# A change to a kernel

A Trainium2 kernel in raw Bass. Each change is traced through the code before it is run; then its result is given, and at the end why.

## The inputs

From the reference program:

~~~python
D_MODEL = 1024
BATCH = 1
SEQ = 512
DEPTH = 2
N_META = 16
NORM_EPS = 1e-6
SSM_D_INNER = 2 * D_MODEL
SSM_HEAD_DIM = 64
SSM_HEADS = SSM_D_INNER // SSM_HEAD_DIM
SSM_GROUPS = 4
SSM_HEADS_PER_GROUP = SSM_HEADS // SSM_GROUPS
SSM_STATE = 128
SSM_CONV = 4
SSM_CHUNK = 256
SSM_CONV_DIM = SSM_D_INNER + 2 * SSM_GROUPS * SSM_STATE
SSM_IN_DIM = SSM_D_INNER + SSM_CONV_DIM + SSM_HEADS
SB_HEAD_DIM = 64
SB_HEADS = D_MODEL // SB_HEAD_DIM
SB_WIDTH = SB_HEADS * SB_HEAD_DIM
SB_Q_BLOCK = 128
D_FF = 256 * ((8 * D_MODEL // 3 + 255) // 256)
FFN_CONV = 3
HEAD_DIM = 64
FOX_HEADS = 8
RET_HEADS = 8
FOX_WIDTH = FOX_HEADS * HEAD_DIM
RET_WIDTH = RET_HEADS * HEAD_DIM
EVEN_MIX_WIDTH = FOX_WIDTH + RET_WIDTH
FOX_Q_BLOCK = 128
RET_CHUNK = 128
EVEN_SIZES = (FOX_WIDTH, FOX_WIDTH, FOX_WIDTH, FOX_HEADS, RET_WIDTH, RET_WIDTH, RET_WIDTH, EVEN_MIX_WIDTH)
EVEN_IN = sum(EVEN_SIZES)
EVEN_SPLITS = tuple(int(v) for v in np.cumsum(EVEN_SIZES)[:-1])
NSA_HEADS = 16
def setup_inputs(seed=0):
    out = dict(first_inputs(seed))
    for name, value in second_inputs(seed + 1).items():
        if name != "x":
            out[name + "_2"] = value
    return out
def setup_inputs(seed=0):
    import zlib
    import numpy as np
    out = dict(_drawn_inputs(seed))
    spreads = {}
    factors = {'kv_norm': 4.857,
     'sb_norm': 8.0,
     'ffn_norm': 2.926,
     'ffn_conv_b': 2.876,
     'even_b_f_2': 42.352,
     'even_gn_g_2': 2.894,
     'odd_norm_g_2': 3.478,
     'odd_b_gate_2': 7.019,
     'odd_pe_k_2': 8.0,
     'odd_pe_v_2': 3.523}
    for name, (base, spread) in spreads.items():
        noise = np.random.default_rng([zlib.crc32(name.encode()), seed]).standard_normal(out[name].shape)
        drawn = base * np.exp(spread * noise) if base else spread * noise
        out[name] = jnp.asarray(drawn.astype(out[name].dtype))
    for name, factor in factors.items():
        out[name] = (out[name] * factor).astype(out[name].dtype)
    return out
~~~

## The kernel

This version passes the check below. Parts that the changes do not touch are left out, as marked.

~~~python
from contextlib import ExitStack
import numpy as np
import concourse.bass as bass
from concourse import mybir
F32 = mybir.dt.float32
ACT = mybir.ActivationFunctionType
ALU = mybir.AluOpType
AX = mybir.AxisListType
P = 128
D = 1024
KD = D // P
META = 16
S = 512
L = META + S
LH = L // 2
SKIP = META - 2
L1 = L - SKIP
# ... lines 18 to 21 left out
GROUPS = 4
# ... lines 23 to 30 left out
DH = 64
# ... lines 32 to 37 left out
R = 4
SLOT = 2048
PIECES = 4
DK = FT // 2
FIRST = 3
WEIGHT_GAIN = {"sbv": "kv_norm", "sbk": "kv_norm", "sbq": "sb_norm"}
def layout(fields):
    at, out = 0, {}
# ... lines 46 to 63 left out
def ssd_order():
    def projections(g):
        return [("B", g, 0), ("C", g, 0)] + [("x", g, j) for j in range(4)]
    def through(g, tiles):
        out = [("carry", g, 0)]
        then = [("z", g + 1, 0), ("bt", g + 1, 0)] if g + 1 < GROUPS else []
# ... lines 70 to 76 left out
        return out + then + [("pair", g, HPG // 2 - 1)]
# ... lines 78 to 119 left out
STREAM = [("ssd", len(SSD_UNITS)), ("ffn0a", 11), ("down0a", 8), ("ffn0b", 11), ("down0b", 8),
          ("sbv", 4), ("sbk", 4), ("sbq", 4), ("wo", 4),
          ("ffn1a", 11), ("down1a", 8), ("ffn1b", 11), ("down1b", 8),
          ("ev_qf", 2), ("ev_kf", 2), ("ev_vf", 2), ("ev_qr", 2), ("ev_kr", 2), ("ev_vr", 2),
          ("ev_z", 4), ("eout", 4),
# ... lines 125 to 131 stand in the diff
         ("od_q", 8), ("od_g", 1), ("od_kc", 2), ("od_vc", 2), ("od_ks", 2), ("od_kw", 2),
         ("od_vs", 4), ("od_vw", 4), ("od_z", 6), ("ck", 2), ("cv", 2), ("oout", 8)]
SPLIT_RUNS = [("ssd", "od_z"), ("oout", "oout")]
SBU = 3 * SBH // 2
SBW = 1360
# ... lines 137 to 146 left out
    at, out = 0, {}
# ... lines 148 to 154 left out
H0 = {}
N0 = {}
_run, _n, _m = None, 0, 0
for _stage, _units in STREAM:
# ... lines 159 to 161 left out
    if _run is not None:
        RUN_OF[_stage], H0[_stage] = _run, _n
# ... lines 164 to 169 left out
def build(nc, x_in, stream, down, params_in, tables_in, out):
    ctx = ExitStack()
    with ctx:
# ... lines 173 to 182 left out
        def sem(name):
            if name not in sems:
                sems[name] = ctx.enter_context(nc.semaphore(name))
            return sems[name]
        ring, ring_at = sb_at("ring", [P, R, SLOT])
        par = sb("par", [P, N_PARAMS])
        hT = sb("hT", [P, KD, L])
        uT, uT_at = sb_at("uT", [P, KD, L])
        sq = sb("sq", [P, 2, L])
        sd = sb("sd", [P, L])
        rstd = sd
        ARENA = 30864
        HS = 2
        HRING = ARENA - HS * SLOT
        UH = HRING - KD * L
        arena, arena_at = sb_at("arena", [P, ARENA])
# ... lines 199 to 202 left out
        PD = ctx.enter_context(nc.psum_tensor("PD", [P, 2, BANK], F32))
# ... lines 204 to 222 left out
        round_over("ring", ring_at, HS * SLOT, HS * SLOT)
        round_over("uT", uT_at, 0, KD * L)
# ... lines 225 to 229 left out
        def r32(ap, first=None):
            for at, cols, t in rounded[ap.tensor.name]:
                if at == first or first is None and at <= ap.offset < at + cols:
# ... lines 233 to 236 left out
        uh = arena[:, UH:UH + KD * L].rearrange("p (k l) -> p k l", k=KD)
        uhs = uh[:, :, 0:S]
# ... lines 239 to 242 left out
        def raw_slot(n):
            return ring[:, n % HS, :]
        def rest_slot(n):
            return ring[:, HS + n % HS, :]
        def high_slot(n):
            return arena[:, HRING + n % HS * SLOT:HRING + (n % HS + 1) * SLOT]
        GAINED = H0["sbv"], H0["sbq"] + 4
# ... lines 250 to 260 left out
        def first_column(width):
            return BANK - (width + 2) // 4 * 2 if width > BANK else 0
# ... lines 263 to 265 left out
        PD_flat = PD[:, :, :].rearrange("p a b -> p (a b)")
        def ssd_tile(M):
            return (PS[0], PS[1], PD_flat)[M % 3]
# ... lines 269 to 273 left out
        w_ready = [sem(f"w_ready{r}") for r in range(R)]
        raw_ready = [sem(f"raw_ready{r}") for r in range(HS)]
# ... lines 276 to 302 left out
        def signal(eng, *what):
            eng.drain()
            for s in what:
                eng.sem_inc(s, 1)
# ... lines 307 to 349 left out
        sbm = carve([("kT", 8, L), ("qT", 8, L), ("v", 5, D), ("W", 2, SBW), ("A", 2, SBW), ("SP", 2, SBW),
# ... lines 351 to 416 left out
        def _(sp):
            def load_stage(stage, n, first_unit=0):
# ... lines 419 to 422 left out
                def load(it, r, first):
                    if in_run:
                        h = H0[stage] + r
                        slot, ready = raw_slot(h), raw_ready[h % HS]
                        if run_start and first and r < HS:
                            sp.wait_ge(ps_full, M0[stage])
                        elif not first or h >= HS:
                            done, value = rest_done(h - 2)
                            sp.wait_ge(done, value if first else it * R + value)
                    else:
                        n_ = nth_plain(stage, r)
                        slot, ready = ring[:, n_ % R, :], w_ready[n_ % R]
# ... lines 435 to 437 left out
                        elif stage == "ck":
                            done, value = rest_done(H0["od_z"] + 2 + r)
# ... lines 440 to 444 left out
                        elif n_ >= R:
                            sp.wait_ge(ps_full, used_up(U0[stage] + r - R))
                    sp.dma_start(slot[:, 0:width],
                                 src[bass.ds(it * R + src0 + r, 1), :, :].rearrange("a p n -> (a p) n")
                                 ).then_inc(ready, 16)
# ... lines 450 to 453 left out
                for r in range(first_unit, min(R, n)):
                    load(0, r, True)
                full = n // R
                if full > 1:
                    with sp.Fori(1, full) as it:
                        for r in range(R):
                            load(it, r, False)
                if full:
                    for r in range(n % R):
# ... lines 463 to 472 left out
            for stage, n in STREAM:
# ... lines 474 to 494 left out
                if stage == "od_vw":
                    load_stage("od_z", 1)
                    sp.wait_ge(sem("pad2"), 1)
                    for which, (raw, moved) in enumerate((("kc", 1), ("vc", 1), ("ks", 0), ("kw", 0))):
                        sp.wait_ge(sem("odk_full"), 2 * which + 2)
                        for gg in range(NG):
                            src = odr[raw][DH * (gg % 2):DH * (gg % 2) + DH, gg // 2, :]
                            if moved:
                                dst = od["A2"][:, which, gg, :, :].rearrange("p j c -> p (j c)")
                                w = CB + 2
                                sp.dma_start(dst[0:DH, :], src).then_inc(sem("dup"), 16)
                                sp.dma_start(dst[DH:P, 0:15 * w], src[:, w:16 * w]).then_inc(sem("dup"), 16)
                                sp.dma_start(dst[DH:P, 15 * w:15 * w + CB], src[:, 1:1 + CB]).then_inc(sem("dup"), 16)
                            else:
                                dst = od["ksd" if raw == "ks" else "kwd"][:, gg, :]
                                sp.dma_start(dst[0:DH, :], src).then_inc(sem("dup"), 16)
                                sp.dma_start(dst[DH:P, :], src).then_inc(sem("dup"), 16)
# ... lines 512 to 521 left out
        def _(pe):
# ... lines 523 to 527 left out
            def stats(name, width, tokens=False):
                pc = PC[:, :, :].rearrange("p a b -> p (a b)")
                v0 = first_column(width)
# ... lines 531 to 547 left out
            def project(stage, it, per, j, r, k_n, mcol, moving, high=None, ready=None, within=None, tile=None):
                if tile is None:
                    tile = ssd_tile(j) if stage == "ssd" else tile_of(stage, j)
                width = moving.shape[2]
                v0 = first_column(width)
                cut = lambda w: w[:, 0:k_n * (DK * P if k_n == DK else SLOT) // k_n].rearrange("p (k m) -> p k m", k=k_n)
                w = cut(rest_slot(H0[stage] + r) if high is not None else ring[:, slot_of(stage, r), :])
                for k in range(k_n):
                    if within and k == k_n - 1:
                        within()
                    if ready:
                        pe.wait_ge(ready[0], (ready[1][k] if isinstance(ready[1], list) else ready[1] + k) + 1)
                    for a, b in pieces(width):
                        out_, first, last_ = tile[:, v0 + a:v0 + b], k == 0, k == k_n - 1
                        if high is None:
                            last = mm(out_, w[:, k, mcol:mcol + P], moving[:, k, a:b], start=first, stop=last_)
                        else:
                            wh = cut(high_slot(H0[stage] + r))
                            last = three(out_, w[:, k, mcol:mcol + P], wh[:, k, mcol:mcol + P], moving[:, k, a:b],
                                         high[:, k, a:b], first, last_)
                return last
            def unit_ready(stage, it, r):
                if stage in RUN_OF:
                    done, value = rest_done(H0[stage] + r)
# ... lines 572 to 582 stand in the diff
                                within if new else None).then_inc(ps_full, 1)
            HALVES = [(0, LH), (LH, L)]
            Bs, Btok, S_ = ssd["Bs"], ssd["Btok"], ssd["S"]
            w_dt = prm("w_dt").rearrange("p (k m) -> p k m", k=KD)
            def sel(g, e):
                h = HPG * g + e
# ... lines 589 to 594 left out
            def pe_step(what, g, j):
                M = SSD_M.get((what, g, j))
                t = ssd_tile(M) if M is not None else None
                if M is not None and what not in ("B", "C", "x", "z", "s"):
# ... lines 599 to 612 left out
                elif what in ("B", "C", "x", "z"):
# ... lines 614 to 618 left out
                    project("ssd", 0, 1, M, unit, KD, mcol, uT, uh, first).then_inc(ps_full, 1)
                elif what == "s":
# ... lines 621 to 623 left out
                    project("ssd", 0, 1, M, unit, 4, P * (j % 4), x_of(g), y_high(g),
# ... lines 625 to 678 left out
                elif what == "pair":
                    pe.wait_ge(sem("m0_full"), g + 1)
                    pe.wait_ge(sem("state_full"), 4 * g + 4)
                    heads = [(2 * j + i, t[DH * i:DH * i + DH, :], slice(DH * (2 * j + i), DH * (2 * j + i) + DH)) for i in range(2)]
# ... lines 683 to 706 left out
            def ffn_pe(i):
                n = ffn_width(i)
                for half, part in enumerate("ab"):
                    if half == 0:
                        project_units(f"ffn{i}{part}", range(FIRST), uT[:, :, 0:n], uh[:, :, 0:n],
                                      (u_full, U_BASE[f"ffn{i}"]), lambda: stats(f"ffn{i}", n))
                        project_units(f"ffn{i}{part}", range(FIRST, DK), ul2[:, :, 0:n], uh2[:, :, 0:n],
                                      (sem("n_full"), 8 * i))
                    else:
                        project_units(f"ffn{i}{part}", DK, ul2[:, :, 0:n], uh2[:, :, 0:n])
                    stage = f"down{i}{part}"
                    acts_ready = (sem("act_full"), DK * (2 * i + half))
                    def body(it, count):
                        for r in range(count):
                            unit_ready(stage, it, r)
                            acquire(pe, stage, it, R, r)
                            project(stage, it, R, r, r, DK, 0, *(ffn[x][:, :, META - SKIP if i else 0:n] for x in ("act", "acth")),
# ... lines 724 to 726 left out
            def tokens_major(stage, n_units, moving, high, tokens):
                for r in range(n_units):
                    unit_ready(stage, 0, r)
                    w = rest_slot(H0[stage] + r).rearrange("p (k m) -> p k m", k=KD)
                    for t, at in enumerate(range(0, tokens, P)):
# ... lines 732 to 734 left out
                        wh = high_slot(H0[stage] + r).rearrange("p (k m) -> p k m", k=KD)
                        for k in range(KD):
                            u_, uh_ = (x[:, k, at:at + P] for x in (moving, high))
# ... lines 738 to 740 left out
            project_units("sbv", 4, uT, uh, (u_full, U_BASE["sb"]), lambda: stats("sb", L))
            project_units("sbk", 4, uT, uh)
            pe.wait_ge(sem("vT_full"), 1)
            for t, at in enumerate(range(0, L, P)):
                n = min(P, L - at)
                acquire(pe, "vt", 0, 2, t)
# ... lines 747 to 754 stand in the diff
                if u >= 3:
                    pe.wait_ge(sem("w_exp"), 2 * (u - 3) + 2)
                def part(e, a, key, n, q0, q1, start):
                    rows = slice(DH * e, DH * e + DH)
                    mm(sb_z(u, e)[0:n, a:a + q1 - q0], sbm["kT"][rows, j, key:key + n], sbm["qT"][rows, j, q0:q1],
                       start=start, stop=True, skip_group_check=not start)
                def hide(e, a, q0, q1):
                    return mm(sb_z(u, e)[:, a:a + q1 - q0], ident_b[:, :], hidden_b[:, q0:q1], start=False, stop=True,
                              skip_group_check=True)
                if u % 3 == 0:
                    for e in range(2):
                        part(e, 0, 2 * P, P, 2 * P, L, True)
                    for e in range(2):
                        part(e, 272, 3 * P, P, 3 * P, L, False)
                    for e in range(2):
                        hide(e, 416, 0, META)
                    for e in range(2):
                        part(e, 416, S, META, S, L, False)
                    for e in range(2):
                        hide(e, 0, 0, P)
                        hide(e, 272, 0, P).then_inc(sem("z_full"), 1)
                elif u % 3 == 1:
                    for e in range(2):
                        part(e, 0, P, P, P, L, True)
                    for e in range(2):
                        part(e, 400, 0, P, 0, META, False)
                    for e in range(2):
                        hide(e, 0, 0, P)
                        hide(e, 400, 0, META).then_inc(sem("z_full"), 1)
                else:
                    for e in range(2):
                        part(e, 0, 0, P, META, L, True)
                    for e in range(2):
                        hide(e, 0, META, P).then_inc(sem("z_full"), 1)
            def sb_sums(u):
                def add(e, a, w, rhs):
                    return mm(sb_z(u, e)[:, a:a + rhs.shape[1]], w, rhs, start=False, stop=True, skip_group_check=True)
                for e in range(2):
                    pe.wait_ge(sem("sp_full2"), 2 * u + e + 1)
                    add(e, 0, neg_tri, sbm["SP"][:, e, sb_zone(u)])
                for e in range(2):
                    if u % 3 == 0:
                        pe.wait_ge(sem("later"), 4 * (u // 3) + e + 1)
                        add(e, 400, neg_ones, sbm["SP"][:, e, 416:432])
                        last = add(e, 128, neg_ones, sbm["U"][:, e, 0:144])
                    elif u % 3 == 1:
                        last = add(e, 128, neg_ones, sbm["U"][:, e, 144:416])
                    else:
                        pe.wait_ge(sem("later"), 4 * (u // 3) + e + 3)
                        last = add(e, 112, neg_ones, sbm["U"][:, e, 416:816])
                    last.then_inc(sem("c_full"), 1)
            def sb_outputs(u):
# ... lines 807 to 811 left out
                for n, (q0, a, i, k) in enumerate(parts):
                    q1 = META if q0 == 0 else L
                    for e in range(2):
                        if n == 0:
                            pe.wait_ge(sem("w_exp"), 2 * u + e + 1)
                        at = sb_zone(u).start + a
                        last = mm(sb_out(j)[DH * e:DH * e + DH, q0:q1], sbm["v"][0:k, i, (2 * j + e) * DH:(2 * j + e + 1) * DH],
                                  sbm["W"][0:k, e, at:at + q1 - q0], start=q0 == 2 * P or q0 == 0, stop=True,
# ... lines 820 to 827 stand in the diff
                    sb_scores(u + 2)
                if u:
                    sb_outputs(u - 1)
            sb_outputs(SBU - 1)
            project_units("wo", 4, ol[:, :, SKIP:], oh[:, :, SKIP:], (sem("oT_full"), 0))
            ffn_pe(1)
# ... lines 834 to 840 left out
            for x in "fr":
                project_units(f"ev_q{x}", 2, uv, uhs, (u_full, U_BASE["even"]) if x == "f" else None,
                              (lambda: stats("even", S, True)) if x == "f" else None)
                project_units(f"ev_k{x}", 2, uv, uhs)
# ... lines 845 to 847 left out
            project_units("ev_z", 3, uv, uhs)
            def late_gate(stage, m):
                if m == 0:
                    unit_ready(stage, 0, 3)
                project(stage, 0, 2 * R, 6 + m, 3, KD, m * P, uv, uhs, tile=PD[:, m, :]).then_inc(sem("late_z"), 1)
            def mix_scores(n):
# ... lines 854 to 863 left out
                for m, (a, at, w) in enumerate(mix_parts(n)):
                    for e in range(2):
                        rows = slice(DH * e, DH * e + DH)
# ... lines 867 to 885 left out
            def fox_outputs(n):
# ... lines 887 to 892 left out
                for a, at, w in mix_parts(n):
                    for b in range(a + 1):
                        for e in range(2):
                            last = mm(PD[DH * e:DH * e + DH, 0, a * P:(a + 1) * P],
                                      ev["vf"][:, b, (2 * t + e) * DH:(2 * t + e + 1) * DH],
# ... lines 898 to 901 left out
            def ret_outputs(n):
# ... lines 903 to 906 left out
                for i, at, w in mix_parts(n):
                    for e in range(2):
                        last = mm(PD[DH * e:DH * e + DH, 1, i * P:S], ev["vr"][:, i, (2 * t + e) * DH:(2 * t + e + 1) * DH],
# ... lines 910 to 936 left out
            project_units("eout", 4, yl, yh, (sem("y_full"), [2 * k if k < 4 else 2 * k - 7 for k in range(KD)]))
            project_units("od_q", 4, uv, uhs, (u_full, U_BASE["odd"]), lambda: stats("odd", S, True))
# ... lines 939 to 946 left out
            for x in ("kc", "vc", "ks", "kw"):
                project_units(f"od_{x}", 1, uv, uhs)
            tokens_major("od_vs", 1, uv, uhs, S)
            tokens_major("od_vw", 1, uv, uhs, S)
            project_units("od_z", 3, uv, uhs)
# ... lines 952 to 963 left out
            def compressed():
# ... lines 965 to 971 left out
                for g in range(NG):
                    for hid in range(2):
                        last = mm(PD[:, 0, g * DH:(g + 1) * DH], od["h1v"][:, hid, g, :, :].rearrange("p a b -> p (a b)"),
# ... lines 975 to 1058 left out
            project_units("oout", 4, yl, yh, (sem("y_full"), 8))
            stats("last", S)
        @block.scalar
        def _(act):
            A = nc.scalar.activation
            act.wait_ge(loaded, 16)
            def hand_over(name, h, k, high=None):
                width = h.shape[2]
                act.wait_ge(h_upd, H_BASE[name] + k + 1)
                if high is not None:
                    A(r32(high[:, k, 0:width]), h[:, k, :], ACT.Copy, scale=gain_of(name, k)).then_inc(sem("uh_full"), 1)
# ... lines 1070 to 1103 left out
            def high_part(stage, it, r):
# ... lines 1105 to 1109 left out
                h = H0[stage] + r
                act.wait_ge(raw_ready[h % HS], it * (R // HS) * 16 + 16 * (h // HS + 1))
# ... lines 1112 to 1119 left out
            def high_first(stage):
                for r in range(HS):
                    high_part(stage, 0, r)
            def high_next(stage, it, r):
                high_part(stage, it, r + HS)
            def high_piece(h, n):
                if n == 0:
                    act.wait_ge(raw_ready[h % HS], 16 * (h // HS + 1))
                cut = slice(SLOT // PIECES * n, SLOT // PIECES * (n + 1))
                last = A(r32(high_slot(h)[:, cut]), raw_slot(h)[:, cut], ACT.Copy)
                if n == PIECES - 1:
                    last.then_inc(sem("high_full"), 1)
            def watch(stage, n_tiles, per_unit, each=None):
                for r in range(n_tiles // per_unit):
                    tile_wait(act, stage, 0, n_tiles, (r + 1) * per_unit - 1)
                    high_next(stage, 0, r)
                    if each:
                        for j in range(r * per_unit, (r + 1) * per_unit):
                            each(j)
            high_part("ssd", 0, 0)
            for k in range(KD):
                if k % 2 == 0:
                    act.wait_ge(sem(f"x_in{k // 2}"), 16)
                A(r32(uh[:, k, :]), hT[:, k, :], ACT.Copy, scale=prm("ssd_norm")[:, k:k + 1]).then_inc(sem("uh0_full"), 1)
# ... lines 1144 to 1147 left out
            def act_step(what, g, j):
                M = SSD_M.get((what, g, j))
                t = ssd_tile(M) if M is not None else None
                free = ssd_free(M) if M is not None else None
                if what in ("B", "C", "x", "z", "s") and last_of_unit((what, g, j)):
                    act.wait_ge(ps_full, M + 1)
                    high_part("ssd", 0, SSD_UNIT[what, g, j] + HS)
                if what == "dt":
# ... lines 1156 to 1159 left out
                    A(rstd[:, :], sd[:, :], ACT.Exp, scale=-0.5)
# ... lines 1161 to 1216 left out
            for step in SSD:
                act_step(*step)
                if step[0] == "s" and step[1] == GROUPS - 1:
                    hand_over("ffn0", hT, step[2], uh)
            def ffn_act(i):
# ... lines 1222 to 1224 left out
                for half, part in enumerate("ab"):
                    stage = f"ffn{i}{part}"
                    n0 = DK * (2 * i + half)
                    for r in range(DK):
                        for m, raw in ((0, "rawg"), (1, "rawv")):
                            if raw_tile(i, half, r, m) >= 0:
                                tile_wait(act, stage, 0, 2 * R, 2 * r + m)
                                A(ffn[raw][:, FCONV - 1:FCONV - 1 + n],
                                  tile_of(stage, 2 * r + m)[:, first_column(n):first_column(n) + n], ACT.Copy)
                                signal(act, raw_full, free_of(stage, 2 * r + m))
                        tile_wait(act, stage, 0, 2 * R, 2 * r + 1)
                        high_next(stage, 0, r)
# ... lines 1237 to 1242 left out
                    if half == 0:
                        watch(f"down{i}{part}", 8, 1)
                    elif i == 0:
                        watch(f"down{i}{part}", 8, 1, lambda k: hand_over("sb", hT, k, uh))
                    else:
                        watch(f"down{i}{part}", 8, 1, lambda k: hand_over("even", h2, k, uhs))
# ... lines 1249 to 1261 stand in the diff
                    a_ = sbm["A"][:, e, sb_zone(u)]
                    act.wait_ge(sem("z_top"), 2 * u + e + 1)
                    A(a_, a_, ACT.Exp).then_inc(sem("z_exp"), 1)
                for e in range(2):
                    a_ = sbm["A"][:, e, sb_zone(u)]
                    act.wait_ge(sem("z_exp"), 2 * u + e + 1)
                    A(a_, a_, ACT.Ln, bias=1.0).then_inc(sem("l_full"), 1)
            def sb_weights(u):
                for e in range(2):
                    act.wait_ge(sem("c_full"), 2 * u + e + 1)
                    A(sbm["W"][:, e, sb_zone(u)], sb_z(u, e), ACT.Exp).then_inc(sem("w_exp"), 1)
            def sb_high(j):
                act.wait_ge(sem("o_full"), j + 1)
                A(r32(oh[:, j, :], 0), sb_out(j), ACT.Copy).then_inc(sem("oT_high"), 1)
            for u in range(2):
                sb_softplus(u)
            for u in range(SBU):
# ... lines 1279 to 1284 stand in the diff
            watch("wo", 8, 2, lambda k: hand_over("ffn1", h1, k, uh))
            ffn_act(1)
            deviation("even", S, True)
            watch("ev_qf", 4, 2)
            watch("ev_kf", 4, 2)
            act.wait_ge(sem("fl_v"), 1)
# ... lines 1291 to 1297 left out
            watch("ev_vf", 8, 4)
            watch("ev_qr", 4, 2)
            watch("ev_kr", 4, 2)
            watch("ev_vr", 8, 4)
            def silu_z(stage, z, base, n=8):
                for j in range(n):
                    act.wait_ge(sem("zs_full"), base + j + 1)
                    A(z[:, j, :], z[:, j, :], ACT.Silu)
                    if j % 2:
                        high_next(stage, 0, j // 2)
# ... lines 1308 to 1337 left out
            for n in range(len(MIX) + 4):
# ... lines 1339 to 1355 left out
                if 6 <= n < 6 + PIECES:
                    high_piece(H0["eout"] + 1, n - 6)
            watch("eout", 8, 2, lambda k: hand_over("odd", h2, k, uhs))
            deviation("odd", S, True)
            watch("od_q", 8, 2)
# ... lines 1361 to 1363 left out
            for x in ("kc", "vc", "ks", "kw"):
                watch(f"od_{x}", 2, 2)
            watch("od_vs", 4, 4)
            watch("od_vw", 4, 4)
# ... lines 1368 to 1413 left out
            for i in range(4):
                rows = slice(CB * i, CB * (i + 1))
                A(od["Vbd"][rows, :, i * DH:(i + 1) * DH], PD[rows, 0, 0:256].rearrange("p (g d) -> p g d", g=NG), ACT.Copy)
# ... lines 1417 to 1419 left out
            for n in range(len(ODD) + 3):
# ... lines 1421 to 1428 left out
                if 8 <= n < 8 + HS * PIECES:
                    high_piece(H0["oout"] + (n - 8) // PIECES, (n - 8) % PIECES)
# ... lines 1431 to 1433 left out
        def _(dve):
# ... lines 1435 to 1438 left out
            def take_over(name, h, k, low=None, high=None):
                width = h.shape[2]
                if low is not None:
                    dve.wait_ge(sem("uh_full"), HI_BASE[name] + k + 1)
                    V.scalar_tensor_tensor(r32(low[:, k, 0:width]), h[:, k, :], gain_of(name, k),
                                           split(high[:, k, 0:width]), ALU.mult, ALU.subtract).then_inc(u_full, 1)
# ... lines 1445 to 1483 left out
            def scaled(stage, n, dst, width, scale=None, done=None, each=None, then=None, at=0):
                v0 = first_column(width)
                for j in range(n):
                    tile_wait(dve, stage, 0, 2, j)
                    t = tile_of(stage, j)[:, v0:v0 + width]
                    if scale is None:
                        V.tensor_tensor(dst[:, j, 0:width], t, rstd[:, 0:width], ALU.mult).then_inc(free_of(stage, j), 1)
                    else:
                        V.scalar_tensor_tensor(dst[:, j, 0:width], t, scale, rstd[:, at:at + width], ALU.mult, ALU.mult
                                               ).then_inc(free_of(stage, j), 1)
                    if each:
                        signal(dve, each)
                    if then:
                        then(j)
                if done:
                    signal(dve, done)
# ... lines 1500 to 1688 left out
            for step in SSD:
                dve_step(*step)
                if step[0] == "s" and step[1] == GROUPS - 1 and step[2]:
                    take_over("ffn0", hT, step[2] - 1, uT, uh)
            take_over("ffn0", hT, KD - 1, uT, uh)
            gained = [(stage, r) for stage in WEIGHT_GAIN for r in range(4)]
            def gained_rest(n):
                stage, r = gained[n]
                dve.wait_ge(sem("high_full"), H0[stage] + r + 1)
                rest, raw, top = (slot(H0[stage] + r) for slot in (rest_slot, raw_slot, high_slot))
                for k in range(KD):
                    cut = slice(256 * k, 256 * k + 256)
                    last = V.scalar_tensor_tensor(r32(rest[:, cut]), raw[:, cut], prm(WEIGHT_GAIN[stage])[:, k:k + 1],
                                                  split(top[:, cut]), ALU.mult, ALU.subtract)
                last.then_inc(sem("gained_full"), 1)
            def residual(stage, new=None, h=hT, low=None, high=None):
                width = h.shape[2]
                v0 = first_column(width)
                for j in range(8):
# ... lines 1708 to 1710 left out
                    if new and j:
                        take_over(new, h, j - 1, low, high)
                    if new == "sb" and j == 6:
                        gained_rest(0)
                if new:
                    take_over(new, h, KD - 1, low, high)
                if new == "sb":
                    gained_rest(1)
            def ffn_dve(i):
                width, h = (L1, h1) if i else (L, hT)
# ... lines 1721 to 1732 left out
                def normalised(k):
                    for n in (k, k + 1):
                        V.scalar_tensor_tensor(sq[:, n % 2, 0:width], h[:, n, :], gain_of(f"ffn{i}", n), rstd[:, 0:width],
# ... lines 1736 to 1742 left out
                def scale(r, m):
                    dve.drain()
                    tile_wait(dve, f"ffn{i}a", 0, 2 * R, 2 * r + m)
                    v0 = first_column(width)
                    V.tensor_tensor(ffn[("rawg", "rawv")[m]][:, FCONV - 1:FCONV - 1 + width],
                                    tile_of(f"ffn{i}a", 2 * r + m)[:, v0:v0 + width], rstd[:, 0:width], ALU.mult)
                    signal(dve, free_of(f"ffn{i}a", 2 * r + m))
                scale(0, 0)
                for half, part in enumerate("ab"):
# ... lines 1752 to 1787 left out
                    elif i == 0:
                        residual(f"down{i}{part}", "sb", hT, uT, uh)
                    else:
                        residual(f"down{i}{part}", "even", h2, uv, uhs)
            ffn_dve(0)
            V.tensor_copy(ident_b[:, :], ident)
            V.tensor_copy(hidden_b[:, :], prm("hidden"))
            inverse("sb", L)
# ... lines 1796 to 1803 stand in the diff
                    V.tensor_scalar(sbm["A"][:, e, sb_zone(u)], sb_z(u, e), TOP, None, ALU.min).then_inc(sem("z_top"), 1)
            def sb_keep(u):
                for e in range(2):
                    dve.wait_ge(sem("l_full"), 2 * u + e + 1)
                    V.tensor_tensor(sbm["SP"][:, e, sb_zone(u)], sb_z(u, e), sbm["A"][:, e, sb_zone(u)], ALU.max
                                    ).then_inc(sem("sp_full2"), 1)
            def sb_low(j):
# ... lines 1811 to 1820 stand in the diff
                if u % 3 == 2 and u >= 5:
                    sb_low(u // 3 - 1)
            sb_low(SBH // 2 - 1)
            residual("wo", "ffn1", h1, uT, uh)
            ffn_dve(1)
            inverse("even", S, True)
            scaled("ev_qf", 4, ev["q"][:, 0:4, :], S, DH ** -0.5, sem("ev_full"))
            scaled("ev_kf", 4, ev["k"][:, 0:4, :], S, done=sem("ev_full"))
# ... lines 1829 to 1832 left out
            for e in range(2):
                V.memset(ev["mean"][DH * e:DH * e + DH, DH * e:DH * e + DH], 1.0 / DH)
            tile_wait(dve, "ev_f", 0, 2, 0)
            V.tensor_tensor(fv, tile_of("ev_f", 0)[0:FOXH, 0:S], rstd[0:FOXH, 0:S], ALU.mult)
# ... lines 1837 to 1848 left out
            scaled("ev_qr", 4, ev["q"][:, 4:8, :], S, done=sem("ev_full"))
            scaled("ev_kr", 4, ev["k"][:, 4:8, :], S, done=sem("ev_full"))
# ... lines 1851 to 1853 left out
            def centred(t):
# ... lines 1855 to 1858 left out
                V.scalar_tensor_tensor(v3, total.unsqueeze(2).to_broadcast([P, RETH, DH]), -1.0 / DH, v3,
# ... lines 1860 to 1865 left out
            scaled("ev_z", 6, ev["z"], S, each=sem("zs_full"), then=residual_stream)
            def late_z(z, of, m):
                dve.wait_ge(sem("late_z"), of + m + 1)
                V.tensor_tensor(z[:, 6 + m, :], PD[:, m, :], rstd[:, 0:S], ALU.mult)
# ... lines 1870 to 1946 left out
            scaled("od_q", 8, od["q"], S, DH ** -0.5, sem("od_full"))
# ... lines 1948 to 1952 left out
            for x in ("kc", "vc", "ks", "kw"):
                if x in ("kc", "vc"):
                    for j in range(2):
                        tile_wait(dve, f"od_{x}", 0, 2, j)
                        V.tensor_tensor(by_offset(odr[x])[:, j, :, 0:CB].rearrange("p j c -> p c j"),
                                        tile_of(f"od_{x}", j)[:, 0:S].rearrange("p (c j) -> p c j", j=16),
                                        rstd[:, 0:S].rearrange("p (c j) -> p c j", j=16), ALU.mult
                                        ).then_inc(free_of(f"od_{x}", j), 1)
                else:
                    scaled(f"od_{x}", 2, odr[x], S)
# ... lines 1963 to 1973 left out
            scaled("od_z", 6, od["z"], S, each=sem("zs_full"),
                   then=lambda j: positions() if j == 4 else None)
# ... lines 1976 to 2057 left out
            for k in range(KD):
                V.scalar_tensor_tensor(uv[:, k, :], h2[:, k, :], prm("final_g")[:, k:k + 1], rstd[:, 0:S],
                                       ALU.mult, ALU.mult).then_inc(sem("out_full"), 1)
        @block.gpsimd
        def _(pool):
            G = nc.gpsimd
            pool.wait_ge(loaded, 16)
            def rest(h, width):
                low, raw, high = (slot(h) for slot in (rest_slot, raw_slot, high_slot))
                for a in range(0, width, width // PIECES):
                    cut = slice(a, a + width // PIECES)
                    last = G.tensor_tensor(r32(low[:, cut]), raw[:, cut], split(high[:, cut]), ALU.subtract)
                last.then_inc(sem("rest_full"), 1)
            def piece(h, n):
                low, raw, high = (slot(h) for slot in (rest_slot, raw_slot, high_slot))
                if n == 0:
                    pool.wait_ge(sem("high_full"), h + 1)
                cut = slice(SLOT // PIECES * n, SLOT // PIECES * (n + 1))
                last = G.tensor_tensor(r32(low[:, cut]), raw[:, cut], split(high[:, cut]), ALU.subtract)
                if n == PIECES - 1:
                    last.then_inc(sem("rest_full"), 1)
            def rests(first, last, skip=0, units=None):
                names = [stage for stage, _ in STREAM if stage in RUN_OF]
                for stage in names[names.index(first):names.index(last) + 1]:
                    if stage in WEIGHT_GAIN:
                        continue
                    width, n = width_of(stage), dict(STREAM)[stage]
                    a = skip if stage == first else 0
                    b = units if units and stage == last else n
                    def body(it, count):
                        for r in range(count):
                            pool.wait_ge(sem("high_full"), it * R + H0[stage] + r + 1)
                            rest(H0[stage] + r, width)
                    if (a, b) == (0, n):
                        steps(pool, n, R, body)
                    else:
                        for r in range(a, b):
                            pool.wait_ge(sem("high_full"), H0[stage] + r + 1)
                            rest(H0[stage] + r, width)
            for h in range(HS):
                for n in range(PIECES):
                    piece(h, n)
# ... lines 2100 to 2108 left out
            def pool_step(what, g, j):
# ... lines 2110 to 2113 left out
                elif (what, g) == ("s", GROUPS - 1):
                    h = SSD_UNIT[what, g, 3] + HS
                    if j:
                        square_sum(j - 1)
                    if 3 <= j < 3 + PIECES:
                        piece(h, j - 3)
                elif what in ("B", "C", "x", "z", "s"):
                    h = SSD_UNIT[what, g, j] + HS
                    if last_of_unit((what, g, j)):
                        for n in range(PIECES):
                            piece(h, n)
            for step in SSD:
                pool_step(*step)
            square_sum(KD - 1)
# ... lines 2128 to 2134 stand in the diff
                if zone == 0:
                    if j:
                        pool.wait_ge(sem("later"), 4 * j)
                    G.tensor_tensor(u_[:, 128:144], sp_[:, 400:416], sp_[:, 416:432], ALU.add)
                    G.tensor_copy(u_[:, 0:128], sp_[:, 272:400])
                    G.tensor_copy(u_[:, 144:272], sp_[:, 0:128])
                    pool.drain()
                    G.tensor_tensor(u_[:, 272:416], sp_[:, 128:272], u_[:, 0:144], ALU.add).then_inc(sem("later"), 1)
                else:
                    G.tensor_copy(u_[:, 416:544], sp_[:, 432:560])
                    pool.wait_ge(sem("later"), 4 * j + e + 1)
                    G.tensor_tensor(u_[:, 544:816], sp_[:, 560:832], u_[:, 144:416], ALU.add).then_inc(sem("later"), 1)
            for j in range(SBH // 2):
# ... lines 2148 to 2153 stand in the diff
                    f = mix_before(n)[0]
                    for e in range(2):
                        if e == 0:
                            pool.wait_ge(sem("fx_r"), f + 1)
                        for m, (a, at, w) in enumerate(mix_parts(n)):
# ... lines 2159 to 2161 left out
                if 10 <= n < 10 + PIECES:
                    piece(H0["eout"] + 1, n - 10)
            rests("eout", "od_z", skip=HS)
# ... lines 2165 to 2175 left out
            for n, (kind, t, u) in enumerate(ODD):
                f, c = odd_before(n)
                if kind == "blocks":
# ... lines 2179 to 2186 left out
                    continue
# ... lines 2188 to 2199 left out
                if 16 <= f < 16 + HS * PIECES:
                    piece(H0["oout"] + (f - 16) // PIECES, (f - 16) % PIECES)
            rests("oout", "oout", skip=HS)
# ... lines 2203 to 2207 left out
def pack(i):
    f = np.float32
    W = i["ssd_w_in"][0]
    cols = lambda w, a, n, step=256: [tile_w(w, KD, a + step * u, a + step * (u + 1)) for u in range(n)]
    units = []
    for what, g, j in SSD_UNITS:
        if what == "B":
            b, c = 2 * DI + P * g, 2 * DI + P * (GROUPS + g)
            units.append(tile_w(np.concatenate([W[:, b:b + P], W[:, c:c + P]], 1), KD, 0, 256))
        elif what == "s":
            units.append(tile_w(i["ssd_w_out"][0][512 * g:512 * (g + 1)], 4, P * j, P * j + 512))
        else:
            units += cols(W, (DI if what == "x" else 0) + 512 * g + P * j, 1)
# ... lines 2221 to 2225 left out
    units += up(0)
    kv = i["w_kv"]
    units += cols(kv, D, 4) + cols(kv, 0, 4) + cols(i["sb_w_q"][0], 0, 4) + cols(i["sb_w_o"][0], 0, 4) + up(1)
    ev = i["even_w_in_2"][0]
    for a in (0, 512, 1024, 1544, 2056, 2568):
        units += cols(ev, a, 2)
    units += cols(ev, 3080, 4) + cols(i["even_w_out_2"][0], 0, 4)
    od = i["odd_w_in_2"][0]
    units += cols(od, 0, 4)
    for n in (0, 1, 2, 4, 3, 5):
        units += cols(od, 1024 + 256 * n, 1)
    units += cols(od, 2608, 4)
    for w in (i["odd_wk1_2"][0], i["odd_wv1_2"][0]):
        units += [tile_w(w, 16, P * m, P * (m + 1)) for m in range(2)]
    units += cols(i["odd_w_out_2"][0], 0, 4)
    stream = np.stack(units)
# ... lines 2242 to 2245 left out
        at, n = PARAMS[name]
# ... lines 2247 to 2261 left out
    put("d_skip", np.repeat(i["ssd_d_skip"][0], DH).reshape(16, P).T)
# ... lines 2263 to 2271 left out
    wk2 = i["odd_wk2_2"][0].reshape(2, P, DH).transpose(1, 0, 2)
    put("wk2", np.concatenate([wk2, wk2], 2))
    put("wv2", i["odd_wv2_2"][0].reshape(2, P, DH).transpose(1, 0, 2))
# ... lines 2275 to 2318 left out
~~~

## The check

Each version is built for the chip and then run in the instruction-level simulator with its race detector on. The run must end, and the outputs must be finite and agree with the reference within bounds. A version can fail by a data race, a semaphore race, a deadlock, NaN or inf, wrong values, a read of memory that it has not written, or a refusal by the build. The simulator fills memory that was never written with NaN and refuses most reads of bytes that still belong to an earlier tile. The race detector takes semaphore waits and drains, with what follows from them, as order. Queue order serves between TensorE's matmuls and transposes, except in the row-tile case below; on another engine it does not order a compute instruction's write after an earlier compute instruction's read, whatever the distance. It also counts as data races, when nothing orders them, two engines on one PSUM bank and 32-partition quadrant, reads included; two matmuls from different row tiles of one tiling mode into one bank and quadrant; and two Pool instructions in which different Q7 cores both read or both write the same 16 partitions, the cores being counted from each operand's start partition. A wait on an engine's compute instruction covers its earlier compute instructions. Most reads of SBUF or PSUM bytes last written under another tensor's name are refused, padding included.

## Change 1, to the kernel above

~~~diff
--- before.py
+++ after.py
@@ -125,7 +125,7 @@
           ("od_q", 4), ("od_kc", 1), ("od_vc", 1), ("od_ks", 1), ("od_kw", 1), ("od_vs", 1),
           ("od_vw", 1), ("od_z", 4), ("ck", 2), ("cv", 2), ("oout", 4)]
 TILES = [("ssd", len(SSD_M)), ("ffn0a", 22), ("down0a", 8), ("ffn0b", 22), ("down0b", 8),
-         ("sbv", 8), ("sbk", 8), ("vt", 5), ("sbq", 8), ("wo", 8),
+         ("sbv", 8), ("sbk", 8), ("vt", 5), ("sbq", 7), ("wo", 8),
          ("ffn1a", 22), ("down1a", 8), ("ffn1b", 22), ("down1b", 8),
          ("ev_qf", 4), ("ev_kf", 4), ("ev_f", 1), ("ev_vf", 8), ("ev_qr", 4), ("ev_kr", 4), ("ev_vr", 8),
          ("ev_z", 6), ("eout", 8),
@@ -572,11 +572,15 @@
                     pe.wait_ge(done, it * R + value)
                 else:
                     pe.wait_ge(w_ready[slot_of(stage, r)], 16 * it + 16 * (nth_plain(stage, r) // R + 1))
-            def project_units(stage, units, moving, high=None, ready=None, within=None):
+            def project_units(stage, units, moving, high=None, ready=None, within=None, last_tile=None):
                 first = units[0] if isinstance(units, range) else 0
                 for r in units if isinstance(units, range) else range(units):
                     unit_ready(stage, 0, r)
                     for m in range(2):
+                        if last_tile is not None and m == 1:
+                            project(stage, 0, 2 * R, 2 * r + m, r, KD, m * P, moving, high, tile=last_tile
+                                    ).then_inc(sem("late_q"), 1)
+                            continue
                         acquire(pe, stage, 0, 2 * R, 2 * r + m)
                         new = r == first and m == 0
                         project(stage, 0, 2 * R, 2 * r + m, r, KD, m * P, moving, high, ready if new else None,
@@ -747,8 +751,8 @@
                 for k in range(KD):
                     last = nc.tensor.transpose(tile_of("vt", t)[0:n, k * P:(k + 1) * P], vT[:, k, at:at + n], ident)
                 last.then_inc(ps_full, 1)
-            project_units("sbq", 4, uT[:, :, SKIP:], uh[:, :, SKIP:])
-            pe.wait_ge(sem("qkv_full"), 3)
+            q_in = uT[:, :, SKIP:], uh[:, :, SKIP:]
+            project_units("sbq", 3, *q_in)
             neg_tri, neg_ones = prm("neg_tri"), prm("neg_ones")
             def sb_scores(u):
                 j = u // 3
@@ -820,8 +824,11 @@
                                   skip_group_check=True)
                 if u % 3 == 2:
                     last.then_inc(sem("o_full"), 1)
-            for u in range(2):
-                sb_scores(u)
+            pe.wait_ge(sem("qkv_full"), 3)
+            sb_scores(0)
+            project_units("sbq", range(3, 4), *q_in, last_tile=PD_flat)
+            pe.wait_ge(sem("qkv_full"), 4)
+            sb_scores(1)
             for u in range(SBU):
                 sb_sums(u)
                 if u + 2 < SBU:
@@ -1249,13 +1256,14 @@
             ffn_act(0)
             deviation("sb", L)
             watch("sbv", 8, 2)
-            watch("sbk", 8, 2)
+            watch("sbk", 6, 2)
             for t, at in enumerate(range(0, L, P)):
                 n = min(P, L - at)
                 tile_wait(act, "vt", 0, 2, t)
                 A(sbm["v"][0:n, t, :], tile_of("vt", t)[0:n, :], ACT.Copy).then_inc(free_of("vt", t), 1)
             signal(act, sem("qkv_full"))
-            watch("sbq", 8, 2)
+            high_next("sbk", 0, 3)
+            watch("sbq", 6, 2)
             nc.scalar.preload_act_table_set("natural_log_exp_and_others")
             def sb_softplus(u):
                 for e in range(2):
@@ -1279,6 +1287,10 @@
                 sb_weights(u)
                 if u + 2 < SBU:
                     sb_softplus(u + 2)
+                if 2 <= u < 2 + PIECES:
+                    if u == 2:
+                        act.wait_ge(sem("late_q"), 1)
+                    high_piece(H0["wo"] + 1, u - 2)
                 if u >= 3 and u % 3 == 0:
                     sb_high(u // 3 - 1)
             sb_high(SBH // 2 - 1)
@@ -1796,8 +1808,6 @@
             scaled("sbv", 8, vT, L, done=sem("vT_full"), then=lambda j: gained_rest(2 + j // 2) if j % 2 else None)
             scaled("sbk", 8, sbm["kT"], L, done=sem("qkv_full"), then=lambda j: gained_rest(6 + j // 2) if j % 2 else None)
             V.memset(sbm["qT"][:, :, 0:SKIP], 0.0)
-            scaled("sbq", 8, sbm["qT"][:, :, SKIP:], L1, DH ** -0.5, sem("qkv_full"),
-                   then=lambda j: gained_rest(10 + j // 2) if j in (1, 3) else None, at=SKIP)
             def sb_softplus(u):
                 for e in range(2):
                     dve.wait_ge(sem("z_full"), 2 * u + e + 1)
@@ -1811,10 +1821,22 @@
                 dve.wait_ge(sem("oT_high"), j + 1)
                 V.tensor_tensor(r32(ol[:, j, :], 0), sb_out(j), split(oh[:, j, :], 0), ALU.subtract
                                 ).then_inc(sem("oT_full"), 1)
-            for u in range(2):
-                sb_softplus(u)
-            for u in range(2):
-                sb_keep(u)
+            def queries(j):
+                if j == 0:
+                    signal(dve, sem("qkv_full"))
+                if j in (1, 3):
+                    gained_rest(10 + j // 2)
+                if j == 5:
+                    sb_softplus(0)
+                if j == 6:
+                    sb_keep(0)
+            scaled("sbq", 7, sbm["qT"][:, :, SKIP:], L1, DH ** -0.5, then=queries, at=SKIP)
+            dve.wait_ge(sem("late_q"), 1)
+            V.scalar_tensor_tensor(sbm["qT"][:, 7, SKIP:], PD_flat[:, first_column(L1):first_column(L1) + L1], DH ** -0.5,
+                                   rstd[:, SKIP:L], ALU.mult, ALU.mult)
+            signal(dve, sem("qkv_full"))
+            sb_softplus(1)
+            sb_keep(1)
             for u in range(2, SBU):
                 sb_softplus(u)
                 sb_keep(u)
@@ -2128,7 +2150,7 @@
             pool.sem_inc(sem("total_full"), 1)
             for n in range(PIECES):
                 piece(H0["ffn0a"] + 1, n)
-            rests("ffn0a", "wo", skip=HS, units=HS)
+            rests("ffn0a", "wo", skip=HS, units=1)
             def sb_later(j, e, zone):
                 sp_, u_ = sbm["SP"][:, e, :], sbm["U"][:, e, :]
                 pool.wait_ge(sem("sp_full2"), 6 * j + 2 * zone + e + 1)
@@ -2148,6 +2170,8 @@
                 for zone in range(2):
                     for e in range(2):
                         sb_later(j, e, zone)
+                        if j == 2:
+                            piece(H0["wo"] + 1, 2 * zone + e)
             rests("wo", "eout", skip=HS, units=1)
             for n in range(len(MIX)):
                 if MIX[n][0] == "fox":
~~~

### Trace

1. Hunks, in order.
 - TILES: sbq 8 to 7, which moves M0 and the tile parity of every later stage by one.
 - project_units: `last_tile`; its m == 1 projection skips `acquire` and increments late_q, not ps_full.
 - PE: sbq units 0-2 first, then scores(0), unit 3 (second half into PD_flat), scores(1); qkv_full waits of 3 and 4.
 - ACT: watch sbk 6, `high_next("sbk", 0, 3)` after the vt copies, watch sbq 6, and wo unit 1's high slot in four pieces at u = 2..5.
 - DVE: `queries(j)` hooks, a separate op for q tile 7, softplus/keep of u = 0 and 1 split apart.
 - Pool: `units=1`, and four pieces of wo unit 1 at j == 2.

2. qkv_full. The increments are ACT's signal after vt, `done=sem("qkv_full")` of sbk, `queries(0)`, and the one after tile 7. The fourth needs late_q, which PE raises only after passing its wait for 3. So 3 means exactly the first three, and 4 means all. scores(0) has j = 0 and of kT and qT reads kT[:,0] and qT[:,0] alone; `signal` drains DVE before its increment, so the SKIP memset and tile 0 have landed. scores(1) is also j = 0.

3. ps_full and the free counts. sbq tiles 0..6 are acquired and increment ps_full: 3 × 2 + 1 = 7, which equals TILES. `scaled("sbq", 7, ...)` waits tiles 0..6 and frees each. Tile 7 increments late_q only. So wo's M0 equals the real count. Named parity after that comes through `tile_of`, `free_of` and M0; their bodies and the fixed-tile users in mix and odd stages are left out.

4. Is the late tile's operand right? Width is L1 = 514, so first_column = 512 - 516 // 4 * 2 = 254. PE writes PD_flat[254:768], and DVE reads `first_column(L1):first_column(L1) + L1`, the same columns. The DVE op has one PSUM input and rstd in SBUF, as `scaled` has. `project` takes `tile=last_tile`, so the column offset agrees, and r = 3 takes the same weight slots as m = 0.

5. Does PD or PS hold anything live? scores(u) waits w_exp of u - 3, so z has three pairs of buffers. Three double-bank tiles plus a two-bank sb_out make 8 banks: PS[0], PS[1], PC, PD. sb_z and sb_out are left out. If sb_z(0) were PD, unit 3 would wipe it; if it were a PS, tiles 4 and 5 might still be under DVE reads. If it is PC, whose sb statistics were consumed before rstd, and sb_out is PD, all is clear: outputs(0) comes after qkv_full 4, by which time DVE has drained its PD read. The printed lines do not fix the assignment, so no fault is shown here.

6. DVE and PE interlock. DVE j = 3 runs gained_rest(11), sbq unit 3's rest, waiting for ACT's high after tile 3. j = 5 frees tile 5, then waits z_full for scores(0); PE has already issued tiles 0..5 and needs only qkv_full 3 from j = 0. PE then acquires tile 6, which needs tile 4 free, done. j = 6 reads tile 6, frees it, and keep(0) waits l_full; ACT is past watch("sbq", 6) and does softplus(0) from z_top. ACT's softplus(1) waits for DVE's softplus(1), which follows late_q and needs no ACT step after softplus(0). No cycle.

7. ACT's earlier move. watch("sbk", 6) highs sbk2, sbk3, sbq0; sbq1 waits until after vt. DVE's gained_rest(9) at sbk j = 7 waits for sbq1's high, but `.then_inc(free_of(stage, j), 1)` comes before the hook, so vt tiles 0 and 1 can be acquired, ACT frees the rest, and sbq1's high follows. The vt tile_waits exceed sbk's ps_full counts, so sbk3's high slot has been read.

8. watch("sbq", 6): r = 0 writes sbq2, r = 1 sbq3, r = 2 wo0. wo1 shares sbq3's slot parity. Its first piece waits late_q, which is incremented by PE's last read of sbq3, and later pieces follow on ACT. high_full rises in unit order: wo0, wo1, then watch("wo") starts with wo2.

9. Pool. `rests(..., units=1)` ends with wo0. At j == 2, `piece(H0["wo"] + 1, 2 * zone + e)` gives n = 0, 1, 2, 3; n = 0 waits wo1's high, n = 3 increments rest_full once. `rests("wo", "eout", skip=HS ...)` resumes at wo2. The rest slot's reader, sbq3, is covered by late_q through high_full. SP's load of wo1 waits on rest_done of sbq3, DVE's gained work at j = 3.

10. Can Pool's wait at j = 2 close a cycle? Pool reaches it after sp_full2 for u = 6, that is after ACT's softplus(6) at its u = 4. ACT must still do u = 5: weights(5) needs sums(5), whose `later` value 4 + e + 3 comes from Pool's finished j = 1. softplus(7) needs scores(7), issued by PE at u = 5 after w_exp of 4. DVE's sb_low(0) at u = 5 needs sb_high(0), done by ACT at u = 3. The fourth piece ends u = 5, so Pool goes on, and sums(6) gets `later`.

11. uT and uh now stay live while A, SP and U are first written: A at queries(5), SP at queries(6), Pool's U soon after, all possibly during unit 3. Would these overlap uh at UH = 30864 - 4096 - 4224 = 22544? The carve's start, dtypes and remaining entries are left out, so no overlap is shown. oh and ol are written after o_full, after unit 3 on PE.

12. sb_keep(0) before softplus(1): the zones of A differ for u = 0 and 1. The reuse of zone 0 at u = 3 waits z_full, which follows w_exp, c_full and sp_full2 of u = 0, so keep's read is ordered before it.

13. Weighing. Semaphore counts, slot turnover and the interlocks close. What remains is unseen: sb_z's banks, the carve's overlap with uh, and parity-dependent tiles in later stages. A fault there would be a data race. The riskiest new access is the projection into PD_flat beside scores(0); on the DVE side it is closed by `pe.wait_ge(sem("qkv_full"), 4)`, and the staging fits z(0) in PC with the outputs in PD. The forecast is a pass.

Verdict before the run: it passes the check (chance of passing: 70 in 100).

### Result

The version failed with a data race.

~~~text
RaceCondition: Single-core race (core 0)
WRITE(arena) without proper synchronization with prior op READ(arena_r22544_52) which is PE instruction #7548, but this WRITE is only synchronized with PE instructions through #7545.
Prior Instruction I-8678 :  PE Matmult out=[dt.float32@PD_set+254:[[1024, 128], [1, 258]]] in=[dt.float32r@arena_r22544_52_set+14:[[8320, 128], [1, 258]], dt.float32r@ring_r4096_49_set+2176:[[4096, 128], [1, 128]]] start_tensor_calc=False stop_tensor_calc=False tile_size=(128, 128) tile_position=(0, 0) 
Current Instruction I-23746 :  PL TensorTensor wait:S[sp_full2]>=2 out=[dt.float32@arena_set+22672:[[30864, 128], [1, 16]]] in=[dt.float32@arena_set+20768:[[30864, 128], [1, 16]], dt.float32@arena_set+20784:[[30864, 128], [1, 16]]] op=AluOpType.add 
~~~

## Trying a fix

Step 11 raised this fault. Arena column 22672, written by the Pool add after `sp_full2>=2` (j = 0, zone 0, e = 1), is `u_[:, 128:144]`. That puts U's second half at 22544, the start of `uh`, which PE #7548 still reads for sbq tile 7. Pool needs `late_q` before that write.

~~~diff
--- before.py
+++ after.py
@@ -2152,4 +2152,5 @@
                 piece(H0["ffn0a"] + 1, n)
             rests("ffn0a", "wo", skip=HS, units=1)
+            pool.wait_ge(sem("late_q"), 1)
             def sb_later(j, e, zone):
                 sp_, u_ = sbm["SP"][:, e, :], sbm["U"][:, e, :]
~~~

`late_q` rises on the last matmul of tile 7, so PE's earlier reads of `uh` precede every write of U. PE reaches it using DVE's weight rests and freed tile 4, with `sb_keep(0)` behind neither, and nothing from Pool beyond what precedes the new wait; no cycle forms. The semaphore never exceeds 1, so no count moves. The risk left is a hidden second fault: tile parity in later stages and the banks of `sb_z`, on lines left out. Chance of passing: 76 in 100.

The patched version passed the check.

The pass confirms that the wait on `late_q` closes the race and that no second fault stood behind it in this check; the patched version was not run on a chip. It is a real cure with slightly more order than needed: the e = 0 half of U ends where `uh` starts, yet its first writes wait too, giving up their overlap with the last projection. A wait before the first e = 1 call of `sb_later` would do.

## Why change 1 failed

The deciding rule is on the Trainium skill's architecture page ("The Big Picture"): engines run in parallel, and unsynchronised access to the same memory is a real hazard. Before the change every sbq projection preceded `sb_scores(0)`, so the chain z_full, z_top, z_exp, l_full, `sp_full2` carried PE's reads of `uh` ahead of U. With unit 3 issued after those scores, that chain alone says nothing of its reads. Tile 6's reads are still covered, because `queries(6)` runs `sb_keep(0)` only after DVE has waited for tile 6. Those of tile 7 are not, because nothing on the way to U waits for `late_q`. A chip could thus compute wrong queries, though how often is not known.

The trace in hindsight. Step 11 reached the place. It asked whether "Pool's U soon after, all possibly during unit 3" would overlap `uh`, then closed with "no overlap is shown" because the rest of the carve was left out. It never added up the printed entries. As float32, kT, qT, v, W, A and SP total 4224 + 4224 + 5120 + 3 × 2720 = 21728 columns, which leaves 816 below `UH` = 22544, while `sb_later` indexes U up to 816 in each of two halves. Above `uh` lies only the high ring, from `HRING` = 26768 to `ARENA` = 30864. With the carve starting at column 0, a U placed after SP therefore had to cross into `uh`. That start and the float32 type are not on the printed lines, but the message bears them out: its Pool operands put SP's second half at 20368, which is 19008 + 1360, and U's second half at 22544, which is 21728 + 816.

The other half was also printed: `sp_full2` at u = 0 comes from `queries(6)`, before any wait for `late_q`. Step 13 named the overlap as a risk, yet forecast a pass and ranked the PD_flat projection as the riskiest access. The patched version's pass bears out the counts of steps 2 and 3.

To carry over. When a projection is moved later than a stage it used to precede, add up the carve in columns and check every buffer that the stage writes against the projection's still-live input. A semaphore chain that begins at an earlier matmul does not cover a later one's reads, unless some step before the write also waits for that later matmul or one after it.
